# A change to a kernel

A Trainium2 kernel in Tile. Each change is traced through the code before it is run; then its result is given, and at the end why.

## The inputs

From the reference program:

~~~python
D_MODEL = 1024
BATCH = 1
SEQ = 256
DEPTH = 2
GRID_W = 64
CTX_LEN = 256
D_MIX = D_MODEL
MIX_W = D_MIX // 4
EPS = 1e-6
GLA_HEADS = 4
GLA_DK = MIX_W // GLA_HEADS // 2
GLA_DV = MIX_W // GLA_HEADS
GLA_RANK = 16
GLA_GATE_NORM = 16.0
GLA_CHUNK = 16
RET_HEADS = 4
RET_DK = MIX_W // RET_HEADS
RET_DV = MIX_W // RET_HEADS
RET_CHUNK = 64
ROPE_BASE = 10000.0
S5_GROUP_CH = 16
S5_GROUPS = MIX_W // S5_GROUP_CH
S5_STATE = 64
DN_HEADS = 4
DN_DK = MIX_W // DN_HEADS
DN_DV = MIX_W // DN_HEADS
DN_CONV = 5
DN_CHUNK = 64
N_EXPERTS = 16
N_GROUPS = 4
EXPERTS_PER_GROUP = N_EXPERTS // N_GROUPS
TOP_K = 2
D_FF_EXPERT = D_MODEL // 2
N_MOD = 6
D_IN = sum(IN_SIZES)
F32 = jnp.float32
kernel_name = 'hybrid_dit_gla_ret_s5_gdn_moe'
~~~

The reference program's inputs, by name, type and shape:

~~~text
x: float32 [1, 256, 1024]
c: float32 [1, 1024]
ctx: float32 [1, 256, 1024]
c_ctx: float32 [1024]
w_ada: float32 [2, 1024, 6144]
b_ada: float32 [2, 6144]
norm_g: float32 [2, 2, 1024]
w_in: float32 [2, 1024, 3120]
w_out: float32 [2, 1024, 1024]
gla_gk_w: float32 [2, 2, 16, 128]
gla_gk_b: float32 [2, 2, 128]
ret_decay_logit: float32 [2, 2, 4]
s5_lambda_re: float32 [2, 2, 16, 64]
s5_lambda_im: float32 [2, 2, 16, 64]
s5_log_dt: float32 [2, 2, 16]
s5_b_re: float32 [2, 16, 64, 16]
s5_b_im: float32 [2, 16, 64, 16]
s5_c_re: float32 [2, 16, 16, 64]
s5_c_im: float32 [2, 16, 16, 64]
s5_d: float32 [2, 256]
s5_glu_w: float32 [2, 256, 256]
s5_glu_b: float32 [2, 256]
dn_conv_w: float32 [2, 5, 768]
dn_a_log: float32 [2, 2, 4]
dn_dt_bias: float32 [2, 2, 4]
router_w: float32 [1024, 16]
router_b: float32 [16]
moe_w_gate: float32 [2, 16, 1024, 512]
moe_w_up: float32 [2, 16, 1024, 512]
moe_w_down: float32 [2, 16, 512, 1024]
final_norm_g: float32 [1024]
~~~

## The kernel

This version passes the check below. Parts that the changes do not touch are left out, as marked.

~~~python
import numpy as np
import concourse.bass as bass
import concourse.tile as tile
from concourse import mybir
F32 = mybir.dt.float32
F32R = mybir.dt.float32r
BF16 = mybir.dt.bfloat16
I32 = mybir.dt.int32
AF = mybir.ActivationFunctionType
ALU = mybir.AluOpType
AX = mybir.AxisListType
PSUM = bass.MemoryType.PSUM
D = 1024
T = 512
LC = 256
EPS = 1e-6
FLOOR = -43.0
def shape_consts():
    c = {}
    p = np.arange(128)
    u, r = p[:, None], p[None, :]
    c["ident"] = (u == r).astype(np.float32)
# ... lines 23 to 25 left out
    c["ones64"] = (u // 64 == r // 64).astype(np.float32)
    s32, r32 = p[:, None] % 32, np.arange(32)[None, :]
    c["diag2"] = 2.0 * (s32 == r32).astype(np.float32)
    for lv in (32, 16, 8, 4, 2):
        h = lv // 2
        c[f"glam{lv}"] = ((s32 // lv == r32 // lv) & (s32 // h != r32 // h)).astype(np.float32)
    ch = u // 32 == r // 32
    c["dn_af"] = (ch & (u > r)).astype(np.float32)
    c["dn_ab"] = (ch & (u < r)).astype(np.float32)
    c["dn_one"] = ch.astype(np.float32)
    c["dn_cf"] = (ch & (u <= r)).astype(np.float32)
    c["dn_cb"] = (ch & (u >= r)).astype(np.float32)
    c["dn_ci"] = (u // 32 == np.arange(4)[None, :]).astype(np.float32)
    s32, r32 = p[:, None] % 32, np.arange(32)[None, :]
    c["dn_bf"] = (s32 <= r32).astype(np.float32)
    c["dn_bb"] = (s32 >= r32).astype(np.float32)
    c["dn_bi"] = (s32 == r32).astype(np.float32)
    c["dn_mf"] = np.where(r32 >= s32, 0.0, -30000.0).astype(np.float32)
    c["dn_mb"] = np.where(r32 <= s32, 0.0, -30000.0).astype(np.float32)
    c["ones"] = np.ones((128, 128), np.float32)
    c["before"] = (u < r).astype(np.float32)
    c["iota"] = np.broadcast_to(r - 10000.0, (128, 128)).astype(np.float32)
    c["desc16"] = np.broadcast_to(16.0 - np.arange(16), (128, 16)).astype(np.float32)
    c["asc16"] = np.broadcast_to(np.arange(16), (128, 16)).astype(np.float32)
    c["pick"] = ((u % 32) == np.arange(2)[None, :]).astype(np.float32)
    c["half"] = (u // 64 == np.arange(2)[None, :]).astype(np.float32)
    c["pos"] = np.maximum(r - u, 0).astype(np.float32)
    c["neg"] = np.maximum(u - r, 0).astype(np.float32)
    c["one_i"] = 1.0 + c["ident"]
    c["row_f"] = np.broadcast_to(r + 1.0, (128, 128)).astype(np.float32)
    c["row_b"] = np.broadcast_to(128.0 - r, (128, 128)).astype(np.float32)
    c["col8"] = np.concatenate([np.repeat(127.0 - u, 4, 1), np.repeat(u, 4, 1)], 1).astype(np.float32)
    c["swap"] = ((u ^ 1) == r).astype(np.float32)
    nf = 16
    t = np.arange(256)
    inv = np.float32(10000.0) ** (-np.arange(nf, dtype=np.float32) / nf)
    ang = np.concatenate([(t // 64).astype(np.float32)[:, None] * inv, (t % 64).astype(np.float32)[:, None] * inv], 1)
    ang = np.repeat(ang, 2, axis=1).T
    ang = np.concatenate([ang, ang], 0)
    c["rope_c"] = np.cos(ang).astype(np.float32)
    c["rope_s"] = (np.sin(ang) * np.where(p % 2 == 0, -1.0, 1.0)[:, None]).astype(np.float32)
    c["bd32x64"] = (u // 32 == np.arange(256)[None, :] // 64).astype(np.float32)
    return c
EARLY = ("ident", "eps", "ones", "pick")
class Consts:
    def __init__(self, nc, pool, src):
        self.nc, self.src, self.at = nc, src, {}
        blocks = self.blocks()
        widths = [sum(v.shape[1] for n, v in blocks.items() if (n in EARLY) == e) for e in (True, False)]
        self.t = [pool.tile([128, w], F32, name=f"consts{i}") for i, w in enumerate(widths)]
        at = [0, 0]
        for n, v in blocks.items():
            i = int(n not in EARLY)
            self.at[n] = (i, at[i], at[i] + v.shape[1])
            at[i] += v.shape[1]
    @staticmethod
    def blocks():
        b = shape_consts()
        return {n: b[n] for n in sorted(b, key=lambda n: n not in EARLY)}
    def load(self, i):
        a = self.t[0].shape[1]
        self.nc.sync.dma_start(self.t[i], self.src[:, a:] if i else self.src[:, :a])
    def __getitem__(self, k):
        i, a, b = self.at[k]
        return self.t[i][:, a:b]
    @staticmethod
    def array():
        return np.ascontiguousarray(np.concatenate(list(Consts.blocks().values()), axis=1).astype(np.float32))
class K:
    def __init__(self, tc, C, ps, u, sm, ring):
        self.tc, self.nc, self.C, self.ps, self.up, self.sm, self.rp = tc, tc.nc, C, ps, u, sm, ring
        self.eps = C["eps"]
        self.track = "a"
        self.cls, self.at, self.phase = 0, {}, 0
    def bank(self, name, track=None):
        t = track or self.track
        return self.ps.tile([128, 512], F32, name="ps_" + name, tag=t, bufs=BANKS[t])
    def u(self, name, n=1024, track=None):
        t = track or self.track
        return self.up.tile([128, 1024], F32, name=name, tag=t, bufs=TILES[t])[:, :n]
    def order(self, i):
        t = self.tc
        self.at[self.cls] = t.cur_priority
        self.cls = i = i + self.phase
        t.cur_priority = self.at.setdefault(i, 100000 * i)
    def ring(self, name="ring", which=0):
        return self.rp.tile([128, 2048], F32, name=name, tag=f"ring{which}", bufs=RINGS[which])
    def parts(self, src, name, track="w"):
        n = int(np.prod(src.shape[1:]))
        out = []
        for x in ("hi", "lo"):
            t = self.u(f"{name}_{x}", n, track).bitcast(F32R)[:src.shape[0]]
            if len(src.shape) == 3:
                t = t.rearrange("p (a n) -> p a n", a=src.shape[1])
            out.append(t)
        self.nc.scalar.activation(out[0], src, AF.Copy)
        self.nc.vector.tensor_tensor(out[1], src, out[0].bitcast(F32), ALU.subtract)
        return out
    def exp_ln(self):
        self.tc.keep_in_program_order(self.nc.scalar.preload_act_table_set("natural_log_exp_and_others"))
    def s(self, name, shape, bufs=1):
        return self.sm.tile(shape, F32, name=name, tag=name, bufs=bufs)
def sigmoid(nc, t):
    nc.scalar.activation(t, t, AF.Ln, bias=1.0)
    nc.scalar.activation(t, t, AF.Exp, scale=-1.0)
def gla(k, qT, kT, v, zT, gkw, t0):
    nc, C = k.nc, k.C
    nt = 4 - t0
    q0 = t0 * 128
    NQ = nt * 128
    la = k.u("gla_la").rearrange("p (t n) -> p t n", t=4)
    for half in range(2):
        lo = k.bank("gla")
        lov = lo.rearrange("p (t n) -> p t n", t=2)
        for t in range(2):
            tt = 2 * half + t
            nc.tensor.matmul(lov[:, t], zT[:, tt * 128:(tt + 1) * 128], gkw, start=True, stop=True)
        a = k.u("gla_abs", 512)
        nc.scalar.activation(a, lo, AF.Abs)
# ... lines 145 to 165 left out
    S = [{}, {}]
# ... lines 167 to 183 left out
    A = []
# ... lines 185 to 187 left out
    AD = k.u("gla_AD", 4 * nt * 32).rearrange("p (h t r) -> p h t r", h=4, t=nt)
# ... lines 189 to 219 left out
    for lvs in ((64, 1, 32, 16), (8, 4, 2)):
        xs = [level(lv) if lv > 1 else (qT, kT[:, q0:]) for lv in lvs]
        for h0 in (0, 2):
            p = [k.bank("gla") for _ in range(2)]
            for n, lv in enumerate(lvs):
                xq, xk = xs[n]
                o = n * nt * 32
                for t in range(nt):
# ... lines 228 to 253 left out
    for hp in range(2):
        o = k.bank("gla")
        for t in range(nt):
            tt = t + t0
            oc = o[:, t * 128:(t + 1) * 128]
            inter = [(d, S[d][tt]) for d in range(2) if tt in S[d]]
            for e in range(2):
                h = 2 * hp + e
                nc.tensor.matmul(oc[64 * e:64 * e + 64], v[:, tt, 64 * h:64 * h + 64], A[h][:, t], start=True,
                                 stop=False)
            for i, (d, s) in enumerate(inter):
                nc.tensor.matmul(oc, s[:, 128 * hp:128 * hp + 128], qi[:, d, t * 128:(t + 1) * 128], start=False,
                                 stop=i == len(inter) - 1)
        nc.scalar.activation(oT[:, hp], o[:, :NQ], AF.Copy)
    return oT
def norm_gate(k, oT, gT, center=False):
    nc, C = k.nc, k.C
    n = oT.shape[-1]
# ... lines 272 to 289 left out
def ret(k, qT, kT, v, dlog, t0):
    nc, C = k.nc, k.C
    nt = 4 - t0
    NQ = nt * 128
# ... lines 294 to 316 left out
    for x, o in ((kT, 256), (qT, 256 - t0 * 128)):
        m = k.u("ret_m", 512).rearrange("p (a n) -> p a n", a=2)
        p = k.bank("ret")
        pv = p.rearrange("p (a n) -> p a n", a=2)
        xs = x[:, :, o:o + 256]
        for hp in range(2):
            nc.tensor.matmul(pv[:, hp], C["swap"], xs[:, hp], start=True, stop=True)
        nc.vector.tensor_tensor(m, pv, C["rope_s"][:, None].to_broadcast([128, 2, 256]), ALU.mult)
        nc.gpsimd.tensor_tensor(xs, xs, C["rope_c"][:, None].to_broadcast([128, 2, 256]), ALU.mult)
        nc.vector.tensor_tensor(xs, xs, m, ALU.add)
    kr = k.u("ret_kr").rearrange("p (t n) -> p t n", t=4)
    for half in range(2):
        p = k.bank("ret")
        for t in range(2):
            for hp in range(2):
                o = (2 * t + hp) * 128
                tt = 2 * half + t
                nc.tensor.transpose(p[:, o:o + 128], kT[:, hp, tt * 128:(tt + 1) * 128], C["ident"])
        nc.scalar.activation(kr[:, 2 * half:2 * half + 2].rearrange("p t n -> p (t n)"), p, AF.Copy)
    S = [{}, {}]
# ... lines 337 to 357 left out
    A = []
# ... lines 359 to 361 left out
    for t1 in range(0, nt, 2):
        pp = [k.bank("ret") for _ in range(2)]
        for t in range(2):
            for hp in range(2):
                for e in range(2):
                    tt = (t1 + t) * 128
                    o = (hp * 2 + t) * 128
                    ep = slice(64 * e, 64 * e + 64)
                    nc.tensor.matmul(pp[e][:, o:o + 128], kT[ep, hp, t0 * 128 + tt:t0 * 128 + tt + 128],
                                     qT[ep, hp, tt:tt + 128], start=True, stop=True)
        for e in range(2):
            for hp in range(2):
# ... lines 374 to 396 left out
def tri_inverse(nc, N, G, X, P):
    def view(t, row, col, n, nr, ncol, step):
        return bass.AP(tensor=t.tensor, offset=t.offset + col * 32 + row,
                       ap=[list(t.ap[0]), [step, n], [32, ncol], [1, nr]])
    nc.vector.tensor_scalar(view(G, 1, 0, 16, 1, 1, 66), view(N, 1, 0, 16, 1, 1, 66), -1.0, None, op0=ALU.mult)
    for b in (2, 4, 8):
        nb = 16 // b
        step = 2 * b * 33
        C, A = view(N, b, 0, nb, b, b, step), view(G, 0, 0, nb, b, b, step)
        B, O = view(G, b, b, nb, b, b, step), view(G, b, 0, nb, b, b, step)
# ... lines 407 to 416 left out
    def dot(eng, out, left, right, nr, ncol, nk, scratch):
        pv = scratch[:, :ncol * nr * nk].rearrange("p (c r k) -> p c r k", c=ncol, r=nr)
        eng.tensor_tensor(pv, left.rearrange("p k r -> p r k")[:, None].to_broadcast([128, ncol, nr, nk]),
                          right[:, :, None].to_broadcast([128, ncol, nr, nk]), ALU.mult)
        if eng is nc.vector:
            eng.tensor_reduce(out, pv, op=ALU.add, axis=AX.X)
        else:
            while nk > 2:
                nk //= 2
                eng.tensor_tensor(pv[:, :, :, :nk], pv[:, :, :, :nk], pv[:, :, :, nk:2 * nk], ALU.add)
            eng.tensor_tensor(out, pv[:, :, :, 0], pv[:, :, :, 1], ALU.add)
# ... lines 428 to 434 left out
def dn(k, dram, xs, cw, gab, prm, t0):
    nc, C = k.nc, k.C
    nt = 4 - t0
    NQ = nt * 128
# ... lines 439 to 477 left out
        for half in range(2):
# ... lines 479 to 502 left out
    pv = p[:, :64].rearrange("p (a t n) -> p a t n", a=2, t=4)
# ... lines 504 to 526 left out
        pv = p.rearrange("p (q r) -> p q r", q=16)
# ... lines 528 to 563 left out
    N, G = k.u("dn_N"), k.u("dn_G")
# ... lines 565 to 567 left out
    X = k.u("dn_X", 512)
    P = [p[:, i:i + 1024] for p in (k.ring("dn_P", 1), k.ring("dn_P", 1)) for i in (0, 1024)]
# ... lines 570 to 590 left out
    for d in range(2):
        f = slice(4 * d, 4 * d + 4)
        VB = vr if d else k.u("dn_VB").rearrange("p (t h n) -> p t h n", t=4, h=4)
# ... lines 594 to 606 left out
        for half in range(2):
# ... lines 608 to 650 left out
    for n in range(16):
        for d in range(2):
# ... lines 653 to 655 left out
            S = sbd[d][n % 2]
            if n:
# ... lines 658 to 662 left out
                if t >= t0:
                    q = c * 32 - t0 * 128
                    for hp in range(2):
                        nc.tensor.matmul(oo[hp][:, q:q + 32], S[:, hp], qi[d][:, hp, q:q + 32], start=hp not in begun,
                                         stop=False, skip_group_check=True)
                        begun.add(hp)
        if n == 15:
# ... lines 670 to 690 left out
    for hp in range(2):
        for t in range(nt):
            for h in range(2):
                hh = 2 * hp + h
                for d in range(2):
                    nc.tensor.matmul(oo[hp][64 * h:64 * h + 64, t * 128:(t + 1) * 128], us[d][:, t + t0, hh],
                                     bd[d][t // 2][:, 4 * (t % 2) + hh], start=False, stop=d == 1, skip_group_check=True)
        nc.scalar.activation(oT[:, hp], oo[hp][:, :NQ], AF.Copy)
    yield oT
def cmul(nc, eng, o, a, b, tmp, neg_im=False):
    eng.tensor_tensor(o[0], a[0], b[0], ALU.mult)
    eng.tensor_tensor(tmp, a[1], b[1], ALU.mult)
    eng.tensor_tensor(o[0], o[0], tmp, ALU.subtract)
    eng.tensor_tensor(o[1], a[0], b[1], ALU.mult)
    eng.tensor_tensor(tmp, a[1], b[0], ALU.mult)
    if neg_im:
        nc.vector.scalar_tensor_tensor(o[1], o[1], -1.0, tmp, op0=ALU.mult, op1=ALU.subtract)
    else:
        eng.tensor_tensor(o[1], o[1], tmp, ALU.add)
def s5_steps(k, lam):
# ... lines 711 to 713 left out
    def w(i):
        return sm[:, i]
    TWO_PI = 6.283185307179586
# ... lines 717 to 725 left out
    for c in (c1, c2, c3):
        v.scalar_tensor_tensor(th, kk, -c, th, op0=ALU.mult, op1=ALU.add)
    v.tensor_scalar(th, th, 3.1415925, -3.1415925, op0=ALU.min, op1=ALU.max)
    nc.scalar.activation(su, th, AF.Sin)
    nc.scalar.activation(kk, th, AF.Sin, scale=0.5)
# ... lines 731 to 763 left out
def s5(k, dram, dramk, st, get, bc, dskip, gw, gb, t0):
    nc, C = k.nc, k.C
# ... lines 766 to 783 left out
        pv = pw[:, i].rearrange("p n g -> p g n")
# ... lines 785 to 795 left out
    def spread(eng, name, h, src, a0, pp, neg):
        gs = slice(8 * h, 8 * h + 8)
        o = [k.u(name).rearrange("p (g t c) -> p g t c", g=8, t=8) for _ in range(2)]
        tm = k.u("s5_tm").rearrange("p (g t c) -> p g t c", g=8, t=8)
        cmul(nc, eng, o, [src[:, a0 + i, gs, None].to_broadcast([128, 8, 8, 16]) for i in range(2)],
             [pp[:, i, gs, :, None].to_broadcast([128, 8, 8, 16]) for i in range(2)], tm, neg_im=neg)
        return o
    def matrices(h):
        F = spread(e, "s5_F", h, bbv, 0, pin, False)
# ... lines 805 to 814 left out
        E = spread(v, "s5_E", h, bcv, 2, pout, True)
# ... lines 816 to 841 left out
    W = [k.u("s5_W").rearrange("p (g n) -> p g n", g=16) for _ in range(2)]
    R = k.u("s5_R")
# ... lines 844 to 865 left out
    for h in range(2):
        inj, E, Tm = M0 if h == 0 else matrices(1)
        hs = slice(8 * h, 8 * h + 8)
        I = k.u("s5_I").rearrange("p (a g n) -> p a g n", a=2, g=8)
# ... lines 870 to 902 left out
        pv = p[:, :8 * nch].rearrange("p (g n) -> p g n", g=8)
        for g in range(8):
            gg = 8 * h + g
            nc.tensor.matmul(pv[:, g], Tm[:, g], u[:, gg, c0:], start=True, stop=False)
            for i in range(2):
                nc.tensor.matmul(pv[:, g], E[i][:, g].rearrange("p t c -> p (t c)"), W[i][:, gg, c0:], start=False,
                                 stop=i == 1)
        nc.scalar.activation(y[:, hs], pv, AF.Copy)
# ... lines 911 to 914 left out
    g2 = 2.0 * float(np.sqrt(2.0 / np.pi))
    v.tensor_scalar(z, z, FLOOR / g2, None, op0=ALU.max)
    nc.scalar.activation(z, z, AF.Exp, scale=-g2)
    sigmoid(nc, z)
# ... lines 919 to 930 left out
    for o in range(2):
# ... lines 932 to 935 left out
        x = k.u("s5_e", n)
        v.tensor_scalar(x, p[:, :n], gb[:, o:o + 1], FLOOR, op0=ALU.add, op1=ALU.max)
        nc.scalar.activation(x, x, AF.Exp, scale=-1.0)
        sigmoid(nc, x)
# ... lines 940 to 942 left out
SECTIONS = dict(gq=(0, 128), gk=(128, 256), gv=(256, 512), gg=(512, 768), gz=(768, 800), rq=(800, 1056), rk=(1056, 1312),
                rv=(1312, 1568), rg=(1568, 1824), su=(1824, 2080), dq=(2080, 2336), dk=(2336, 2592), dv=(2592, 2848),
                dg=(2848, 3104), ab=(3104, 3120))
LOADS = (("dk",), ("dv",), ("dq",), ("gz", "ab"), ("gv",), ("gq", "gk"), ("su",), ("rk",), ("rq",), ("rv",), ("gg",), ("dg",),
         ("rg",))
CAPS = (128, 96)
PARTS = ((6, 6, 0), (6, 2, 0))
VIA = 15
KEPT = ("gz", "gv", "gqk", "rk", "rv", "rq", "gg", "dg", "rg")
def width(load):
    return sum(SECTIONS[n][1] - SECTIONS[n][0] for n in load)
def small_params(a):
    def per_part(x):
        x = np.asarray(x)
        return np.moveaxis(x.reshape(-1, 128), 1, 0)
    def everywhere(x):
        x = np.asarray(x).reshape(1, -1)
        return np.broadcast_to(x, (128, x.size))
    blocks = {}
    if a is None:
        z = np.zeros
        a = dict(b_ada=z((2, 6144)), norm_g=z((2, 2, 1024)), final_norm_g=z(1024), c=z((1, 1024)), c_ctx=z(1024),
                 s5_lambda_re=z((2, 2, 16, 64)), s5_lambda_im=z((2, 2, 16, 64)), s5_log_dt=z((2, 2, 16)),
                 s5_d=z((2, 256)), s5_glu_b=z((2, 256)), ret_decay_logit=z((2, 2, 4)), dn_dt_bias=z((2, 2, 4)),
                 dn_a_log=z((2, 2, 4)), dn_conv_w=z((2, 5, 768)), router_b=z(16), router_w=z((1024, 16)))
    blocks["b_ada"] = per_part(a["b_ada"])
    blocks["norm_g"] = per_part(a["norm_g"])
    blocks["final_g"] = per_part(a["final_norm_g"])
    blocks["c"] = np.concatenate([per_part(a["c"])[:, :, None], per_part(a["c_ctx"])[:, :, None]], 2).reshape(128, 16)
    lam = [np.asarray(a[n]).transpose(1, 3, 0, 2) for n in ("s5_lambda_re", "s5_lambda_im")]
    lam.append(np.repeat(np.asarray(a["s5_log_dt"]).transpose(1, 0, 2)[:, None], 64, 1))
    blocks["lam"] = np.stack(lam, 2).reshape(128, 96)
    for i in range(2):
        d = np.zeros((4, 32, 4, 16), np.float32)
        dd = np.asarray(a["s5_d"])[i].reshape(4, 4, 16)
        for c in range(16):
            d[:, c, :, c] = dd[:, :, c].T
        blocks[f"skip{i}"] = d.reshape(128, 64)
        blocks[f"glu_b{i}"] = per_part(np.asarray(a["s5_glu_b"])[i])
        dl = np.asarray(a["ret_decay_logit"])[i]
        blocks[f"ret{i}"] = np.concatenate(
            [everywhere(dl), np.repeat(dl.reshape(2, 2, 2).transpose(2, 0, 1).reshape(2, 4), 64, 0)], 1)
        blocks[f"dn{i}"] = np.concatenate([everywhere(np.asarray(a["dn_dt_bias"])[i]),
                                           everywhere(np.asarray(a["dn_a_log"])[i])], 1)
        blocks[f"cw{i}"] = np.asarray(a["dn_conv_w"])[i].T.reshape(6, 128, 5).transpose(1, 0, 2).reshape(128, 30)
    blocks["router_b"] = everywhere(a["router_b"])
    blocks["router_w"] = np.asarray(a["router_w"]).reshape(8, 128, 16).transpose(1, 0, 2).reshape(128, 128)
    return blocks
def arrays(a):
    a = {n: np.asarray(x) for n, x in a.items()}
    out = {"consts": Consts.array()}
    out["params"] = np.concatenate(list(small_params(a).values()), 1)
    xx = np.concatenate([a["ctx"][0], a["x"][0]], 0)
    out["xT"] = xx.T.reshape(8, 128, 512).transpose(1, 0, 2).reshape(128, 4096)
    out["w_ada"] = a["w_ada"].reshape(2, 2, 4, 128, 12, 512).transpose(0, 4, 1, 3, 2, 5).reshape(24, 2, 128, 2048)
    w = a["w_in"].reshape(2, 8, 128, 3120)
    for j, load in enumerate(LOADS):
        cols = np.concatenate([w[..., SECTIONS[n][0]:SECTIONS[n][1]] for n in load], -1)
        out[f"w_in{j}"] = cols.transpose(0, 2, 1, 3).reshape(2, 128, -1)
    out["w_out"] = a["w_out"].reshape(2, 8, 128, 4, 256).transpose(0, 3, 2, 1, 4).reshape(8, 128, 2048)
    g = a["moe_w_gate"].reshape(32, 2, 4, 128, 512).transpose(0, 1, 3, 2, 4).reshape(32, 2, 128, 2048)
    u = a["moe_w_up"].reshape(32, 2, 4, 128, 512).transpose(0, 1, 3, 2, 4).reshape(32, 2, 128, 2048)
    d = a["moe_w_down"].reshape(32, 4, 128, 2, 512).transpose(0, 3, 2, 1, 4).reshape(32, 2, 128, 2048)
    out["w_moe"] = np.concatenate([g, u, d], 1)
    gk = np.zeros((2, 33, 256), np.float32)
    gk[:, :16, :128] = a["gla_gk_w"][:, 0]
    gk[:, 16:32, 128:] = a["gla_gk_w"][:, 1]
    gk[:, 32] = a["gla_gk_b"].reshape(2, 256)
    out["gkw"] = gk
    bc = []
    for n in ("s5_b_re", "s5_b_im"):
        bc.append(np.tile(a[n].transpose(0, 2, 1, 3).reshape(2, 64, 256), (1, 2, 1)))
    for n in ("s5_c_re", "s5_c_im"):
        bc.append(np.tile(a[n].transpose(0, 3, 1, 2).reshape(2, 64, 256), (1, 2, 1)))
    out["s5_bc"] = np.stack(bc, 2).reshape(2, 128, 1024)
    out["glu_w"] = a["s5_glu_w"].reshape(2, 2, 128, 256).transpose(0, 2, 1, 3).reshape(2, 128, 512)
    return {n: np.ascontiguousarray(x, dtype=np.float32) for n, x in out.items()}
def mods(k, P, sc, w, mod, layer, part):
    nc, C = k.nc, k.C
# ... lines 1022 to 1033 left out
def rstd(k, xT, lo, hi):
    nc, C = k.nc, k.C
    n = hi - lo
    p = k.bank("rstd")
    for r in range(4):
        sq = k.u("sq", 2 * n).rearrange("p (a n) -> p a n", a=2)
        nc.scalar.activation(sq, xT.t[r].rearrange("p (a n) -> p a n", a=2)[:, :, lo:hi], AF.Square)
        for e in range(2):
            j = 2 * (r % 2) + e
            nc.tensor.matmul(p[32 * j:32 * j + 32, :n], C["ones"][:, :32], sq[:, e], start=r < 2, stop=r >= 2)
    s = k.u("rs", n)
    nc.scalar.activation(s, p[:, :n], AF.Copy)
    q = k.bank("rstd")
    nc.tensor.matmul(q[:, :n], C["ones"], s, start=True, stop=True)
    r = k.u("rstd", n)
    nc.scalar.activation(r, q[:, :n], AF.Ln, bias=k.eps, scale=1.0 / (32 * D))
# ... lines 1050 to 1052 left out
    def __init__(self, k, name, n, track="w", dt=F32):
        self.n, self.per = n, 1024 // n
        self.t = [k.u(name, track=track).bitcast(dt) for _ in range(8 // self.per)]
    def __call__(self, i, a=0, b=None):
        o = (i % self.per) * self.n
        return self.t[i // self.per][:, o + a:o + (self.n if b is None else b)]
def modulate(k, xT, g, mod, shift, lo, parts):
    nc = k.nc
    n = T - lo
    A = k.s("mod_A", [128, 8, 2], bufs=2)
    nc.vector.scalar_tensor_tensor(A, mod[:, 8 * shift + 8:8 * shift + 16], 1.0, g[:, :, None].to_broadcast([128, 8, 2]),
                                   op0=ALU.add, op1=ALU.mult)
    r = rstd(k, xT, lo, T)
    out = [Rows(k, "h_hi", n, dt=F32R), Rows(k, "h_lo", n, dt=F32R)] if parts else Rows(k, "h2", n)
    for i in range(8):
        h = k.u("h", n) if parts else out(i)
# ... lines 1069 to 1083 left out
def product3(nc, p, x, w, i, n, step=512):
    m = p.shape[-1]
    for a, b in ((0, 0), (0, 1), (1, 0)):
        for o in range(0, m, step):
            c = slice(o, min(o + step, m))
            nc.tensor.matmul(p[:, c], x[a], w[b][:, c], start=i + a + b + o == 0, stop=i == n - 1 and a == 1,
                             skip_group_check=True)
def project(k, hT, w, load, t0, take, ready=()):
    nc = k.nc
    name = load[0]
    ready = list(ready)
    def parts(src):
        if ready:
            return ready.pop(0)
        k.order(0)
        q = k.parts(src, "wi")
        k.order(2)
        return q
    def done(*a):
        k.order(0)
        take(*a)
        k.order(2)
    if name in ("gv", "rv"):
        ws = []
        for i in (0, 4):
            q = parts(w[:, i:i + 4])
            ws += [(q[0][:, j], q[1][:, j]) for j in range(4)]
        for t in (0, 2):
            p = k.bank("project", "p")
            for tt in range(2):
                c = (t + tt) * 128
                for i in range(8):
                    product3(nc, p[:, tt * 256:(tt + 1) * 256], [h(i, c, c + 128) for h in hT], ws[i], i, 8)
            done(name, t, p)
    elif name == "gz":
# ... lines 1119 to 1135 left out
def mixers(k, I, P, S, modulated, load_w, between, layer):
    nc, C = k.nc, k.C
    t0 = 2 * layer
    NQ = T - t0 * 128
# ... lines 1140 to 1142 left out
    def take(name, b, p):
# ... lines 1144 to 1165 left out
        elif name in ("gg", "rg", "dg"):
            nc.vector.tensor_scalar(t[:, b * n:(b + 1) * n], p, FLOOR, None, op0=ALU.max)
        elif name == "su":
            nc.scalar.activation(t[:, b * 512:(b + 1) * 512].rearrange("p (s n) -> p s n", s=8),
# ... lines 1170 to 1175 left out
    def proj(name, w=None, ready=()):
        j = [name in load for load in LOADS].index(True)
        project(k, hT, load_w(j) if w is None else w, LOADS[j], t0, take, ready)
    def kept(name, n=1024):
        t = k.u("k_" + name, n)
        nc.sync.dma_start(t, keep[name][:, :n])
        return t
    def two(t):
        return t.rearrange("p (a n) -> p a n", a=2)
    def four(t):
        return t.rearrange("p (t n) -> p t n", t=4)
    def s5_in():
        return got["su"].rearrange("p (h s n) -> p h s n", h=2, s=8)
    def glu_w():
        gw = k.u("glu_w", 512)
        nc.sync.dma_start(gw, I["glu_w"][layer])
        return gw.rearrange("p (h n) -> p h n", h=2)
# ... lines 1193 to 1242 left out
    return [o_gla, o_ret, o_s5, o_dn]
def out_project(k, ws, mix, xT, mod, t0):
    nc = k.nc
    q0 = t0 * 128
    for m in range(8):
        o = (m % 2) * 128
        q = k.parts(ws[m // 2][:, :, o:o + 128], "wo", "a")
        p = k.bank("out_project", "ap"[m % 2])[:, :T - q0]
        for i in range(8):
            product3(nc, p, [x[:, i] for x in q], [x[:, i % 2] for x in mix[i // 2]], i, 8)
        for s in range(2):
            a, b = (0, LC) if s else (LC, T)
            if a >= q0:
                nc.vector.scalar_tensor_tensor(xT(m, a, b), p[:, a - q0:b - q0], mod[:, 16 + m, s:s + 1], xT(m, a, b),
                                               op0=ALU.mult, op1=ALU.add)
def route(k, h2, P, nt, cap):
    nc, C = k.nc, k.C
    v = nc.vector
    buf = k.u("rt")
    x, sel, ms, oh1, oh2, rank, t = (buf[:, i * 64:i * 64 + nt * 16].rearrange("p (t e) -> p t e", t=nt)
                                     for i in range(7))
    rsel, cwo, cw = (k.s(n, [128, 4, 16])[:, :nt] for n in ("rt_rsel", "rt_cwo", "rt_cw"))
    nc.gpsimd.memset(ms, -1e30)
    p = k.bank("route")
    pv = p[:, :nt * 16].rearrange("p (t e) -> p t e", t=nt)
    rw = P["router_w"].rearrange("p (i e) -> p i e", i=8)
    for i in range(8):
        for tt in range(nt):
            nc.tensor.matmul(pv[:, tt], h2(i, tt * 128, (tt + 1) * 128), rw[:, i], start=i + tt == 0, stop=i == 7,
                             skip_group_check=True)
    v.tensor_scalar(x, pv, FLOOR, None, op0=ALU.max)
    nc.scalar.activation(x, x, AF.Exp, scale=-1.0)
    v.tensor_scalar(x, x, 1.0, None, op0=ALU.add)
    v.reciprocal(x, x)
    v.tensor_tensor(sel, x, P["router_b"][:, None].to_broadcast([128, nt, 16]), ALU.add)
    pr = buf[:, 512:512 + nt * 24].rearrange("p (t g e) -> p t g e", t=nt, g=4)
    sv = sel.rearrange("p t (g e) -> p t g e", g=4)
    for i, (l, r) in enumerate(((sv[..., 0:2], sv[..., 2:4]), (sv[..., 0::2], sv[..., 1::2]),
                                (sv[..., 0:2], sv[..., 3:1:-1]))):
        v.tensor_tensor(pr[..., 2 * i:2 * i + 2], l, r, ALU.add)
    g = k.s("rt_g", [128, 4, 4])[:, :nt]
    m = k.s("rt_m", [128, 4])[:, :nt]
    v.tensor_reduce(g, pr, op=ALU.max, axis=AX.X)
    def first_max(o, src, w):
        n = src.shape[-1]
        mb = m[:, :, None].to_broadcast([128, nt, n])
        v.tensor_reduce(m, src, op=ALU.max, axis=AX.X)
        v.tensor_tensor(o, src, mb, ALU.is_equal)
        v.tensor_tensor(o, o, w[:, None].to_broadcast([128, nt, n]), ALU.mult)
        v.tensor_reduce(m, o, op=ALU.max, axis=AX.X)
        v.tensor_tensor(o, o, mb, ALU.is_equal)
    g1 = k.s("rt_g1", [128, 4, 4])[:, :nt]
    first_max(g1, g, C["desc16"][:, 12:])
    v.copy_predicated(ms.rearrange("p t (g e) -> p t g e", g=4),
                      g1.bitcast(I32)[..., None].to_broadcast([128, nt, 4, 4]), sv)
    first_max(oh1, ms, C["desc16"])
    v.scalar_tensor_tensor(ms, oh1, -4e30, ms, op0=ALU.mult, op1=ALU.add)
    first_max(oh2, ms, C["desc16"])
    v.tensor_tensor(t, oh1, oh2, ALU.add)
    p = k.bank("route")
    pv = p[:, :nt * 16].rearrange("p (t e) -> p t e", t=nt)
    for tt in range(nt):
        for s in range(tt):
            nc.tensor.matmul(pv[:, tt], C["ones"], t[:, s], start=s == 0, stop=False)
        nc.tensor.matmul(pv[:, tt], C["before"], t[:, tt], start=tt == 0, stop=True)
    v.scalar_tensor_tensor(rsel, t, -1e4, pv, op0=ALU.mult, op1=ALU.add)
    q = k.bank("route")
    for tt in range(nt):
        nc.tensor.matmul(q[:, :16], C["ones"], t[:, tt], start=tt == 0, stop=tt == nt - 1)
    v.tensor_copy(rank, pv)
    mx = k.s("rt_mx", [128, 1])
    mxi = k.sm.tile([128, 1], I32, name="rt_mxi", tag="rt_mxi", bufs=2)
    v.tensor_reduce(mx, q[:, :16], op=ALU.max, axis=AX.X)
    v.tensor_copy(mxi, mx)
    r = k.s("rt_r", [128, 2, 4])[:, :, :nt]
    s = k.s("rt_s", [128, 2, 4])[:, :, :nt]
    e = k.s("rt_e", [128, 2, 4])[:, :, :nt]
    for i, oh in enumerate((oh1, oh2)):
        for o, src in ((r, rank), (s, x), (e, C["asc16"][:, None].to_broadcast([128, nt, 16]))):
            v.tensor_tensor(t, oh, src, ALU.mult)
            v.tensor_reduce(o[:, i], t, op=ALU.add, axis=AX.X)
    v.tensor_tensor(m, s[:, 0], s[:, 1], ALU.add)
    v.reciprocal(m, m)
    v.tensor_tensor(s, s, m[:, None].to_broadcast([128, 2, nt]), ALU.mult)
    ok = k.s("rt_ok", [128, 2, 4])[:, :, :nt]
    wm = k.s("rt_wm", [128, 2, 4], bufs=2)[:, :, :nt]
    v.tensor_tensor(cw, oh1, s[:, 0, :, None].to_broadcast([128, nt, 16]), ALU.mult)
    v.tensor_tensor(t, oh2, s[:, 1, :, None].to_broadcast([128, nt, 16]), ALU.mult)
    v.tensor_tensor(cw, cw, t, ALU.add)
    v.scalar_tensor_tensor(cwo, rank, float(cap), cw, op0=ALU.is_ge, op1=ALU.mult)
    v.tensor_scalar(ok, r, float(cap), None, op0=ALU.is_lt)
    v.tensor_tensor(wm, s, ok, ALU.mult)
    v.tensor_scalar(r, r, float(cap - 1), None, op0=ALU.min)
    v.scalar_tensor_tensor(r, e, float(cap), r, op0=ALU.mult, op1=ALU.add)
    v.tensor_scalar(r, r, float(VIA * cap - 1), None, op0=ALU.min)
    v.scalar_tensor_tensor(wm, e, float(VIA), wm, op0=ALU.is_lt, op1=ALU.mult)
    slot = k.sm.tile([128, 2, 4], I32, name="rt_slot", tag="rt_slot", bufs=2)
    v.tensor_copy(slot[:, :, :nt], r)
    return rsel, slot, wm, cwo, mxi, cw
def moe(k, I, P, S, h2, xT, mod, load_e, between, layer):
    nc, C = k.nc, k.C
    cap = CAPS[layer]
    nt = 4 - 2 * layer
    q0 = T - nt * 128
    k.track = "b"
    rsel, slot, wm, cwo, mxi, cw = route(k, h2, P, nt, cap)
    hi, lo = [], []
    for t in range(nt):
# ... lines 1351 to 1353 left out
        for half in range(2):
            p = k.bank("moe", "a")
            for i in range(4):
                nc.tensor.transpose(p[:, i * 128:(i + 1) * 128], h2(4 * half + i, t * 128, (t + 1) * 128), C["ident"])
            c = slice(512 * half, 512 * half + 512)
            nc.scalar.activation(hi[t][:, c], p, AF.Copy)
            nc.vector.tensor_tensor(lo[t][:, c], p, a[:, c], ALU.subtract)
    def add(acc, t):
        c = q0 + t * 128
        s = 1 if c < LC else 0
        for half in range(2):
            p = k.bank("moe")
            for i in range(4):
                o = 512 * half + 128 * i
                nc.tensor.transpose(p[:, i * 128:(i + 1) * 128], acc[:, o:o + 128], C["ident"])
            for i in range(4):
                m = 4 * half + i
                x = xT(m, c, c + 128)
                nc.vector.scalar_tensor_tensor(x, p[:, i * 128:(i + 1) * 128], mod[:, 40 + m, s:s + 1], x, op0=ALU.mult,
                                               op1=ALU.add)
    def split_into(hi, lo, src):
        nc.scalar.activation(hi, src, AF.Copy)
        nc.vector.tensor_tensor(lo, src, hi.bitcast(F32), ALU.subtract)
    def split(w):
        qs = [k.parts(w[:, 1024 * i:1024 * i + 1024], "w") for i in range(2)]
        return [[x[:, 512 * i:512 * i + 512] for x in q] for q in qs for i in range(2)]
    def product(p, xs, ws, first, last):
        n = len(ws)
        for i, ((xh, xl), (wh, wl)) in enumerate(zip(xs, ws)):
            nc.tensor.matmul(p, xh, wh, start=first and i == 0, stop=False)
            nc.tensor.matmul(p, xh, wl, start=False, stop=False)
            nc.tensor.matmul(p, xl, wh, start=False, stop=last and i == n - 1)
    def gather(e):
        sel = k.u("sel", nt * 128).bitcast(F32R).rearrange("p (t s) -> p t s", t=nt)[:, :, :cap]
        nc.vector.tensor_tensor(sel, C["iota"][:, None, :cap].to_broadcast([128, nt, cap]),
                                rsel[:, :, e:e + 1].to_broadcast([128, nt, cap]), ALU.is_equal)
        xr = k.u("xr")
        for half in range(2):
            d = slice(512 * half, 512 * half + 512)
            p = k.bank("gather", "a")
            for t in range(nt):
                nc.tensor.matmul(p[:cap], sel[:, t], hi[t][:, d], start=t == 0, stop=False)
                nc.tensor.matmul(p[:cap], sel[:, t], lo[t][:, d], start=False, stop=t == nt - 1)
            if half:
                nc.vector.tensor_copy(xr[:cap, d], p[:cap])
            else:
                nc.scalar.activation(xr[:cap, d], p[:cap], AF.Copy)
        x = [k.u("xe").rearrange("p (i s) -> p i s", i=8)[:, :, :cap] for _ in range(2)]
        for half in range(2):
            p = k.bank("gather", "a")
            pv = p[:, :4 * cap].rearrange("p (i s) -> p i s", i=4)
            for i in range(4):
                o = 512 * half + 128 * i
                nc.tensor.transpose(pv[:, i], xr[:cap, o:o + 128], C["ident"][:cap, :cap])
            i = slice(4 * half, 4 * half + 4)
            nc.scalar.activation(x[0][:, i].bitcast(F32R), pv, AF.Copy)
            nc.vector.tensor_tensor(x[1][:, i].bitcast(F32R), pv, x[0][:, i], ALU.subtract)
        if e >= VIA:
            s = k.u("back", nt * 128).rearrange("p (t s) -> p t s", t=nt)[:, :, :cap]
            nc.vector.tensor_tensor(s, sel, cw[:, :, e:e + 1].to_broadcast([128, nt, cap]), ALU.mult)
            p = k.bank("back", "a")
            for t in range(nt):
                nc.tensor.transpose(p[:cap, t * 128:(t + 1) * 128], s[:, t], C["ident"])
            b = k.u("backT", nt * 256).bitcast(F32R).rearrange("p (a n) -> p a n", a=2)[:cap]
            split_into(b[:, 0], b[:, 1], p[:cap, :nt * 128])
            back.append(b)
        return [(x[0][:, i].bitcast(F32R), x[1][:, i].bitcast(F32R)) for i in range(8)]
    def into(xs, e, j):
        p = k.bank("up", "p")[:cap]
        for half in range(2):
            product(p, xs[4 * half:4 * half + 4], split(weight(e, j + half)), half == 0, half == 1)
        return p
    def weight(e, i):
        return load_e(e, i) if e else first[i]
    Y = S["Y"][layer]
    back, before, ys = [], [], []
    xs = gather(0)
    first = [load_e(0, i) for i in range(6)]
    n = nc.values_load(mxi[:1], min_val=0, max_val=T)
    with k.tc.If(n > cap):
        NT = nt * 128
        acc = [k.u("ov_acc") for _ in range(nt)]
        for a in acc:
            nc.gpsimd.memset(a, 0.0)
        with k.tc.For_i(0, 16, 1) as e:
            def weights(i):
                src = I["w_moe"][bass.ds(e + 16 * layer, 1), i].rearrange("a p n -> p (a n)")
                ws = [k.u("ov_w", track="w") for _ in range(2)]
                for h in range(2):
                    nc.sync.dma_start(ws[h], src[:, 1024 * h:1024 * h + 1024])
                return [w[:, o:o + 512] for w in ws for o in (0, 512)]
            ws = [weights(0) + weights(1), weights(2) + weights(3)]
            act = []
            for f in range(4):
                pg, pu = k.bank("moe"), k.bank("moe")
                for w, p in zip(ws, (pg, pu)):
                    for i in range(8):
                        nc.tensor.matmul(p[:, :NT], w[i][:, f * 128:f * 128 + 128], h2(i), start=i == 0, stop=i == 7)
                if f % 2 == 0:
                    act.append(k.u("ov_act"))
                a = act[-1][:, (f % 2) * NT:(f % 2 + 1) * NT]
                nc.scalar.activation(a, pg[:, :NT], AF.Silu)
                nc.vector.tensor_tensor(a, a, pu[:, :NT], ALU.mult)
            for half in range(2):
                ws = weights(4 + half)
                for t in range(nt):
                    p = k.bank("moe")
                    for f in range(4):
                        o = (f % 2) * NT + t * 128
                        nc.tensor.matmul(p, act[f // 2][:, o:o + 128], ws[f], start=f == 0, stop=f == 3)
                    c = slice(512 * half, 512 * half + 512)
                    nc.vector.scalar_tensor_tensor(acc[t][:, c], p, cwo[:, t, 0:1], acc[t][:, c], op0=ALU.mult,
                                                   op1=ALU.add)
            tmp = k.s("ov_tmp", [128, 4, 16])[:, :nt]
            nc.vector.tensor_copy(tmp[:, :, :15], cwo[:, :, 1:])
            nc.vector.tensor_copy(cwo[:, :, :15], tmp[:, :, :15])
        for t in range(nt):
            add(acc[t], t)
    pg = into(xs, 0, 0)
    for e in range(16):
        pu = into(xs, e, 2)
        act = k.u("act", 512)
        nc.scalar.activation(act[:cap], pg, AF.Silu)
        if e == 15:
            k.exp_ln()
        nc.vector.tensor_tensor(act[:cap], act[:cap], pu, ALU.mult)
        if e < 15:
            xs = gather(e + 1)
        p = k.bank("actT", "b")
        for f in range(4):
            nc.tensor.transpose(p[:, f * cap:(f + 1) * cap], act[:cap, f * 128:(f + 1) * 128], C["ident"][:cap, :cap])
        aT = k.u("actT").rearrange("p (a n) -> p a n", a=2)[:, :, :4 * cap]
        nc.scalar.activation(aT[:, 0].bitcast(F32R), p[:, :4 * cap], AF.Copy)
        nc.vector.tensor_tensor(aT[:, 1].bitcast(F32R), p[:, :4 * cap], aT[:, 0], ALU.subtract)
        ar = aT.bitcast(F32R)
        acts = [(ar[:, 0, f * cap:(f + 1) * cap], ar[:, 1, f * cap:(f + 1) * cap]) for f in range(4)]
        if e < 15:
            pg = into(xs, e + 1, 0)
        y = k.u("y")
        if e >= VIA:
            ys.append([x.bitcast(F32R)[:cap] for x in (y, k.u("y"))])
        for half in range(2):
# ... lines 1496 to 1511 left out
        if e == VIA - 1:
            for t in range(nt):
                ya, yb = k.u("ya", track="a"), k.u("yb", track="a")
                for i, o in ((0, ya), (1, yb)):
                    nc.gpsimd.indirect_dma_start(out=o, out_offset=None, in_=Y[:VIA * cap],
                                                 in_offset=bass.IndirectOffsetOnAxis(ap=slot[:, i, t:t + 1], axis=0))
                nc.scalar.activation(ya, ya, AF.Copy, scale=wm[:, 0, t:t + 1])
                nc.vector.scalar_tensor_tensor(ya, yb, wm[:, 1, t:t + 1], ya, op0=ALU.mult, op1=ALU.add)
                before.append(ya)
    ps = [k.bank("last", "aaaabbpp"[m])[:, :nt * 128] for m in range(8)]
    for m, p in enumerate(ps):
        for i in range(16 - VIA):
            for n, (u, w) in enumerate(((0, 0), (0, 1), (1, 0))):
                nc.tensor.matmul(p, ys[i][u][:, m * 128:(m + 1) * 128], back[i][:, w], start=i == 0 and n == 0, stop=False,
                                 skip_group_check=True)
    for t in range(nt):
        for m, p in enumerate(ps):
            nc.tensor.matmul(p[:, t * 128:(t + 1) * 128], before[t][:, m * 128:(m + 1) * 128], C["ident"], start=False,
                             stop=True, skip_group_check=True)
    for s in (1, 0):
        a, b = (0, LC) if s else (LC, T)
# ... lines 1533 to 1537 left out
def trunk(tc, I, out):
    nc = tc.nc
    from contextlib import ExitStack
    with ExitStack() as st:
        pool = lambda n, b, **kw: st.enter_context(tc.tile_pool(name=n, bufs=b, **kw))
# ... lines 1543 to 1547 left out
        pt = pp.tile([128, sum(shapes.values())], F32, name="params")
# ... lines 1549 to 1552 left out
        C = Consts(nc, pp, I["consts"])
        C.load(0)
        k = K(tc, C, ps, u, sm, ring)
        def load(src, n=2048, which=0):
            w = k.ring(which=which)
            nc.sync.dma_start(w[:, :n], src)
            return w
        def rows(src):
            x = Rows(k, "xT", T, "b")
            for i, t in enumerate(x.t):
                nc.sync.dma_start(t, src[:, 1024 * i:1024 * i + 1024])
            return x
        xT = rows(I["xT"])
        mod = [pp.tile([128, 48, 2], F32, name=f"mod{i}") for i in range(2)]
        S = dict(dram=[dr.tile([128, 1024], F32, name=f"scratch{i}") for i in range(4)],
                 dram5=[dr.tile([16, 8, 240], F32, name=f"scratch5{i}") for i in range(2)],
                 xT=dr.tile([128, 4096], F32, name="xT_kept"),
                 keep=[{n: dr.tile([128, 1024], F32, name=f"keep_{n}{i}") for n in KEPT} for i in range(2)],
                 Y=[dr.tile([VIA * CAPS[i], 1024], F32, name=f"Y{i}") for i in range(2)])
        S["s5"] = s5_steps(k, P["lam"].rearrange("p (a g) -> p a g", a=3))
        sc = pp.tile([128, 8, 32], F32, name="sc")
        cs, cv = k.s("cs", [128, 16]), P["c"]
        nc.vector.tensor_scalar(cs, cv, FLOOR, None, op0=ALU.max)
        nc.scalar.activation(cs, cs, AF.Exp, scale=-1.0)
        nc.vector.tensor_scalar(cs, cs, 1.0, None, op0=ALU.add)
# ... lines 1578 to 1582 left out
        todo = [(i, j) for i in range(2) for j in range(12)]
        def condition(first=False, both=False):
            i, j = todo.pop(0)
            src = [I["w_ada"][12 * i + j, h] for h in range(2)]
            if first and j == 3:
                w = [[k.u("w_ada", track="w") for _ in range(2)] for _ in src]
                for ts, x in zip(w, src):
                    for a, t in enumerate(ts):
                        nc.sync.dma_start(t, x[:, 1024 * a:1024 * a + 1024])
                w = [[t[:, o:o + 512] for t in ts for o in (0, 512)] for ts in w]
            else:
                w = [load(x, which=h * (first or both)) for h, x in enumerate(src)]
                w = [[t[:, 512 * i:512 * i + 512] for i in range(4)] for t in w]
            mods(k, P, sc, w, mod[i], i, j)
        for _ in range(4):
            condition(True)
        for layer in range(2):
# ... lines 1600 to 1602 left out
            def load_w(j):
                n = 8 * width(LOADS[j])
                return load(I[f"w_in{j}"][layer], n)[:, :n].rearrange("p (i n) -> p i n", i=8)
            def between(n, both=False):
                for _ in range(n):
                    condition(both=both)
            def modulated():
                k.track = "a"
                return modulate(k, xT, g[:, layer, 0], mod[layer], 0, 0, True)
# ... lines 1612 to 1614 left out
            mix = mixers(k, I, P, S, modulated, load_w, between, layer)
            ws = [load(I["w_out"][4 * layer + i], which=i % 2).rearrange("p (i n) -> p i n", i=8) for i in range(4)]
            xT = rows(S["xT"] if layer else I["xT"])
            out_project(k, ws, mix, xT, mod[layer], t0)
            k.order(7)
            between(PARTS[layer][1], True)
            k.order(6)
            k.track = "a"
            h2 = modulate(k, xT, g[:, layer, 1], mod[layer], 3, t0 * 128, False)
            moe(k, I, P, S, h2, xT, mod[layer], lambda e, i: load(I["w_moe"][16 * layer + e, i], which=i % 2),
                between, layer)
        k.track = "b"
# ... lines 1627 to 1633 left out
TILES = dict(a=8, b=12, w=12)
BANKS = dict(a=4, b=2, p=2)
RINGS = (3, 3)
def build(nc, shapes):
    I = {n: nc.dram_tensor("in_" + n, list(s), F32, kind="ExternalInput").ap() for n, s in shapes.items()}
    out = nc.dram_tensor("out", [128, 2048], F32, kind="ExternalOutput").ap()
    with tile.TileContext(nc, schedule_with_timeline_sim=True) as tc:
        trunk(tc, I, out)
def kernel(**inputs):
    import concourse.bacc as bacc
    from concourse.bass_utils import run_bass_kernel_spmd
    arr = arrays(inputs)
    nc = bacc.Bacc("TRN2", target_bir_lowering=False, num_devices=1)
    build(nc, {n: x.shape for n, x in arr.items()})
    r = run_bass_kernel_spmd(nc, [{"in_" + n: x for n, x in arr.items()}], core_ids=[0])
    o = r.results[0]["out"]
    return np.ascontiguousarray(o.reshape(128, 8, 256).transpose(2, 1, 0).reshape(1, 256, 1024))
~~~

## The check

Each version is built for the chip and then run in the instruction-level simulator with its race detector on. The run must end, and the outputs must be finite and agree with the reference within bounds. A version can fail by a data race, a semaphore race, a deadlock, NaN or inf, wrong values, a read of memory that it has not written, or a refusal by the build. The simulator fills memory that was never written with NaN and refuses most reads of bytes that still belong to an earlier tile. Tile gives a tile its slot at its first write; tiles of one tag take their slots in the order in which the code first writes them, while other ready work may be reordered; a deadlock over slots is found when the kernel is built.

## Change 1, to the kernel above

~~~diff
--- before.py
+++ after.py
@@ -48,7 +48,7 @@
     c["desc16"] = np.broadcast_to(16.0 - np.arange(16), (128, 16)).astype(np.float32)
     c["asc16"] = np.broadcast_to(np.arange(16), (128, 16)).astype(np.float32)
     c["pick"] = ((u % 32) == np.arange(2)[None, :]).astype(np.float32)
-    c["half"] = (u // 64 == np.arange(2)[None, :]).astype(np.float32)
+    c["pick16"] = ((u % 32) == np.arange(16)[None, :]).astype(np.float32)
     c["pos"] = np.maximum(r - u, 0).astype(np.float32)
     c["neg"] = np.maximum(u - r, 0).astype(np.float32)
     c["one_i"] = 1.0 + c["ident"]
@@ -986,7 +986,9 @@
                                            everywhere(np.asarray(a["dn_a_log"])[i])], 1)
         blocks[f"cw{i}"] = np.asarray(a["dn_conv_w"])[i].T.reshape(6, 128, 5).transpose(1, 0, 2).reshape(128, 30)
     blocks["router_b"] = everywhere(a["router_b"])
-    blocks["router_w"] = np.asarray(a["router_w"]).reshape(8, 128, 16).transpose(1, 0, 2).reshape(128, 128)
+    w = np.zeros((128, 8, 32), np.float32)
+    w[:, :, :16] = np.asarray(a["router_w"]).reshape(8, 128, 16).transpose(1, 0, 2)
+    blocks["router_w"] = w.reshape(128, 256)
     return blocks
 def arrays(a):
     a = {n: np.asarray(x) for n, x in a.items()}
@@ -1266,10 +1268,14 @@
     p = k.bank("route")
     pv = p[:, :nt * 16].rearrange("p (t e) -> p t e", t=nt)
     rw = P["router_w"].rearrange("p (i e) -> p i e", i=8)
+    q = k.bank("route")[:, :nt * 128]
     for i in range(8):
-        for tt in range(nt):
-            nc.tensor.matmul(pv[:, tt], h2(i, tt * 128, (tt + 1) * 128), rw[:, i], start=i + tt == 0, stop=i == 7,
-                             skip_group_check=True)
+        j = i % 4
+        nc.tensor.matmul(q[32 * j:32 * j + 32], rw[:, i], h2(i), start=i < 4, stop=i >= 4)
+    s = k.u("rt_q", nt * 128)
+    nc.scalar.activation(s, q, AF.Copy)
+    for tt in range(nt):
+        nc.tensor.matmul(pv[:, tt], s[:, tt * 128:(tt + 1) * 128], C["pick16"], start=True, stop=True)
     v.tensor_scalar(x, pv, FLOOR, None, op0=ALU.max)
     nc.scalar.activation(x, x, AF.Exp, scale=-1.0)
     v.tensor_scalar(x, x, 1.0, None, op0=ALU.add)
@@ -1299,21 +1305,16 @@
     v.scalar_tensor_tensor(ms, oh1, -4e30, ms, op0=ALU.mult, op1=ALU.add)
     first_max(oh2, ms, C["desc16"])
     v.tensor_tensor(t, oh1, oh2, ALU.add)
-    p = k.bank("route")
-    pv = p[:, :nt * 16].rearrange("p (t e) -> p t e", t=nt)
-    for tt in range(nt):
-        for s in range(tt):
-            nc.tensor.matmul(pv[:, tt], C["ones"], t[:, s], start=s == 0, stop=False)
-        nc.tensor.matmul(pv[:, tt], C["before"], t[:, tt], start=tt == 0, stop=True)
-    v.scalar_tensor_tensor(rsel, t, -1e4, pv, op0=ALU.mult, op1=ALU.add)
-    q = k.bank("route")
-    for tt in range(nt):
-        nc.tensor.matmul(q[:, :16], C["ones"], t[:, tt], start=tt == 0, stop=tt == nt - 1)
-    v.tensor_copy(rank, pv)
+    pv = k.bank("route")[:, :(nt + 1) * 16].rearrange("p (t e) -> p t e", e=16)
+    nc.tensor.matmul(pv[:, :nt], C["before"], t, start=True, stop=False, skip_group_check=True)
+    for tt in range(1, nt + 1):
+        nc.tensor.matmul(pv[:, tt:], C["ones"], t[:, :nt + 1 - tt], start=False, stop=tt == nt, skip_group_check=True)
+    v.scalar_tensor_tensor(rsel, t, -1e4, pv[:, :nt], op0=ALU.mult, op1=ALU.add)
     mx = k.s("rt_mx", [128, 1])
     mxi = k.sm.tile([128, 1], I32, name="rt_mxi", tag="rt_mxi", bufs=2)
-    v.tensor_reduce(mx, q[:, :16], op=ALU.max, axis=AX.X)
+    v.tensor_reduce(mx, pv[:, nt], op=ALU.max, axis=AX.X)
     v.tensor_copy(mxi, mx)
+    v.tensor_copy(rank, pv[:, :nt])
     r = k.s("rt_r", [128, 2, 4])[:, :, :nt]
     s = k.s("rt_s", [128, 2, 4])[:, :, :nt]
     e = k.s("rt_e", [128, 2, 4])[:, :, :nt]
@@ -1425,10 +1426,11 @@
         return p
     def weight(e, i):
         return load_e(e, i) if e else first[i]
+    first = [load_e(0, i) for i in range(6)]
     Y = S["Y"][layer]
     back, before, ys = [], [], []
     xs = gather(0)
-    first = [load_e(0, i) for i in range(6)]
+    pg = into(xs, 0, 0)
     n = nc.values_load(mxi[:1], min_val=0, max_val=T)
     with k.tc.If(n > cap):
         NT = nt * 128
@@ -1469,7 +1471,6 @@
             nc.vector.tensor_copy(cwo[:, :, :15], tmp[:, :, :15])
         for t in range(nt):
             add(acc[t], t)
-    pg = into(xs, 0, 0)
     for e in range(16):
         pu = into(xs, e, 2)
         act = k.u("act", 512)
~~~

### Trace

**Step 1. Hunks in order.**
- `shape_consts`: `c["half"]` (2 columns) goes and `c["pick16"]` (16 columns) comes, in the second consts tile.
- `small_params`: `router_w` becomes 8 blocks of 32 columns, the upper 16 zero. The params tile grows by 128 floats.
- `route`, logits: a second bank `q` of tag `b`, a new SBUF tile `rt_q` of tag `b`, column-tiled matmuls and a folding matmul with `pick16`.
- `route`, ranks: one bank of nt+1 blocks replaces two banks, and `rank` is copied after `mxi`.
- `moe`: `first` loads move ahead of `gather(0)`. `pg = into(xs, 0, 0)` moves from after the `If` to before it.

**Step 2. Constants and space.** `pick16` has value 1 where u % 32 == e, shape [128, 16]. Growth is (14 + 128) × 4 = 568 bytes per partition. The small-tile total cannot be formed from the printed lines. No printed line uses `C["half"]`; the left-out lines of `ret`, `norm_gate` and others cannot be judged. `pick16` is not in `EARLY`, so it lands in tile 1, as `before` and `iota` do, and has the same loader.

**Step 3. Logits.** `rw` is now [128, 8, 32], since 256 / 8 = 32. `h2(i)` is [128, nt*128]: 512 columns in layer 0, 256 in layer 1. Trip i=0: `q[0:32]`, start. i=3: `q[96:128]`, start. i=4: `q[0:32]`, start False, stop. i=7: `q[96:128]`, stop. Could one group's start clear another group's bits? The Trainium skill's PSUM page states that the clear covers the bank times the quadrants that the matmul writes, and these are four different quadrants. All 128 rows of `q` are written, rows 16..31 of each quadrant with zeros from the padded weights, so nothing NaN enters `s`.

**Step 4. The fold.** `pv[:, tt]` = s[:, 128 columns].T @ pick16, giving [128 tokens, 16], where element e sums rows e, 32+e, 64+e and 96+e. That is i=0,4 plus 1,5 plus 2,6 plus 3,7, hence the full contraction. Each start=True clears bits but leaves data, and no earlier block is accumulated on again. The logits are right up to rounding.

**Step 5. Slots in route.** Tag `b` has two banks. First writes come in the order `q`, `p`, then the rank bank. `q` ends with the `AF.Copy` into `s`, so the third bank gets a slot without needing `pv` freed. `rt_q` ends at the fold matmuls. The later rebinding `s = k.s("rt_s", ...)` comes after them.

**Step 6. Ranks.** With nt=4, `pv` is [128, 5, 16]. The start matmul writes blocks 0..3 and clears the bank's bits. tt=1 writes blocks 1..4 from t blocks 0..3: blocks 1..3 add, while block 4 has its bit clear and is overwritten. tt=2 adds t[0:3] to blocks 2..4. tt=4 adds t[0] to block 4. Block 3 gets before·t3 + ones·(t2 + t1 + t0); block 4 gets ones·(t3 + t2 + t1 + t0). For nt=2 the blocks are 0..2, with the same sums. The mixed add and overwrite is element by element on the same page. `rsel` takes one PSUM and one SBUF input. `rank` is written before the loop that reads it.

**Step 7. Rings and `w` tiles.** Six loads fill rings 3+3 as before, and `gather` takes no ring. `into(xs, 0, 0)` splits `first[0]` and `first[1]`: 4 `w` tiles each. h2 holds 4 `w` tiles in layer 0, so 4 + 8 = 12 fits, and the split tiles end with their matmuls ahead of the `If`. The overflow block's 8 `ov_w` tiles plus h2 also make 12. Intended plan: the `up` bank, tag `p`, stays held across the `If`, which uses only tag `b` banks. That closes.

**Step 8. Does the name `pg` survive the `If`?** The body of `with k.tc.If(n > cap)` is ordinary Python in the scope of `moe`, run once while the kernel is built, whichever way the branch goes at run time. Inside it stands

`pg, pu = k.bank("moe"), k.bank("moe")`

in `for f in range(4)`. No nested function encloses it; only `weights` is a def. So after the block `pg` names the bank of trip f=3, tag `b`. Before the change, `pg = into(xs, 0, 0)` after the block bound it again. That line has moved ahead, so the result of `into` is overwritten as a name and no instruction reads it.

**Step 9. Following the read.** At e=0: `nc.scalar.activation(act[:cap], pg, AF.Silu)`. The into result had been sliced `[:cap]`; this `pg` is a whole [128, 512] tile. In layer 0 cap is 128, so shapes agree and the instruction builds. In layer 1 cap is 96, so `act[:96]` meets 128 partitions of input, a shape mismatch: 96 against 128. Whether the builder refuses that is not stated by the printed lines, though an activation has one partition count for both operands.

**Step 10. What layer 0 reads.** The only writers of that tile are the gate matmuls inside the `If`. Experts get 512·2/16 = 64 tokens on average against a cap of 128, so the branch is probably not taken. Then the tile's first write never executes and its bank still holds the contents of an earlier tag `b` tile, such as a routing bank. The read is of another tile's data. Were the branch taken, the last expert's f=3 gate values would be read: wrong numbers.

**Step 11. Could it deadlock over slots?** The read after the `If` holds f=3's bank. The following `p = k.bank("moe")` tiles in the loop and in `add` need one bank at a time, which the other slot of tag `b` supplies; `actT` comes after the Silu. No cycle follows from the printed lines, though a tile first written in a dynamic loop and read outside it is unusual.

**Step 12. Weighing.** Routing, ranks, rings and tags close. The stale name is certain on every schedule: expert 0's gate comes from a bank that the skipped branch never wrote. The forecast is a refused read of an earlier tile's bytes. A build refusal over the 96 against 128 mismatch in layer 1 comes next, since the build precedes the run; wrong values or a builder complaint over the tile leaving its loop are less likely.

Verdict before the run: it reads memory that it has not written, or goes out of bounds (chance of passing: 3 in 100).

### Result

The version was refused by the build.

~~~text
AssertionError: activation partition size mismatch: AP[0] has 96 partitions, AP[1] has 128 partitions
  line 1648, in kernel: build(nc, {n: x.shape for n, x in arr.items()})
  line 1642, in build: trunk(tc, I, out)
  line 1625, in trunk: moe(k, I, P, S, h2, xT, mod[layer], lambda e, i: load(I["w_moe"][16 * layer + e, i], which=i % 2),
  line 1477, in moe: nc.scalar.activation(act[:cap], pg, AF.Silu)
~~~

## Trying a fix

Steps 8 and 9 already found this. AP[0] with 96 partitions is `act[:cap]` in layer 1. AP[1] with 128 is the overflow block's whole `pg` bank, rebound after `pg = into(xs, 0, 0)` moved ahead of the `If`. The block's gate bank needs another name.

~~~diff
--- before.py
+++ after.py
@@ -1448,6 +1448,6 @@
             act = []
             for f in range(4):
-                pg, pu = k.bank("moe"), k.bank("moe")
-                for w, p in zip(ws, (pg, pu)):
+                og, pu = k.bank("moe"), k.bank("moe")
+                for w, p in zip(ws, (og, pu)):
                     for i in range(8):
                         nc.tensor.matmul(p[:, :NT], w[i][:, f * 128:f * 128 + 128], h2(i), start=i == 0, stop=i == 7)
@@ -1455,5 +1455,5 @@
                     act.append(k.u("ov_act"))
                 a = act[-1][:, (f % 2) * NT:(f % 2 + 1) * NT]
-                nc.scalar.activation(a, pg[:, :NT], AF.Silu)
+                nc.scalar.activation(a, og[:, :NT], AF.Silu)
                 nc.vector.tensor_tensor(a, a, pu[:, :NT], ALU.mult)
             for half in range(2):
~~~

With the block's bank called `og`, expert 0's Silu reads the `[:cap]` slice from `into` in both layers. The other names that the block rebinds are bound again before later use. The `up` bank holds one of two `p` slots across the `If`, which takes only tag `b` banks; 4 + 8 `w` tiles make 12. What remains is the unverified space for 568 more bytes per partition and the new rounding of the logits, both modest risks. Chance of passing: 84 in 100.

The patched version passed the check.

The pass confirms that `og` keeps the `[:cap]` slice under `pg` for expert 0, and that space and slots close; the patched version was not run on a chip. It cures the fault, adds no order and gives up no part of the change. `pu` is still rebound in the block, harmlessly, since `pu = into(xs, e, 2)` follows before any use. The forecast that the other rebound names are safe includes a guess at left-out lines.

## Why change 1 failed

The body of a `with` block and its `for` loops open no Python scope, so a name bound there outlives the block; that follows from the language and the printed code. The rule that output and input of an activation have equal partition counts comes from the message. Before the change, `pg = into(xs, 0, 0)` stood after the block and rebound the name; in layer 0 the shapes agree anyway, since `CAPS` gives 128.

The trace in hindsight. Steps 8 and 9 reached the cause, with the shapes 96 and 128. Step 12 went wrong: it ranked a refused read of "an earlier tile's bytes" first although it noted that "the build precedes the run". Step 9 left the refusal open, while `act[:cap]` against an unsliced bank, with `CAPS = (128, 96)`, showed a mismatch that a build for both layers had to meet before any simulated read. The Trainium skill's SBUF page states that an instruction carries a single count of active channels, so the refusal deserved first place.

Step 10's stale read was never run, since the build stopped first. The patched version does not have it, since `pg` there comes from `into`.

Step 7's "That closes" holds for the intended plan, and the patched version follows that plan; step 8 showed that the failing code does not, since nothing reads the `up` bank of `into(xs, 0, 0)` after the block.

To carry over. When an assignment moves ahead of other code, a Tile `If` or loop block included, search the code between it and its use for the same Python name, since the body of such a block runs at build time and can rebind it. If the partition counts of an activation's input and output then differ in any layer, forecast the build's refusal before a fault that needs the program to run.
